# A change to a kernel

A Trainium2 kernel in raw Bass. Each change is traced through the code before it is run; then its result is given, and at the end why.

## The inputs

From the reference program:

~~~python
D_MODEL = 1024
BATCH = 1
SEQ = 512
DEPTH = 1
GRID_W = 64
CTX_LEN = 256
N_MIXERS = 2
N_A_LAYERS = (DEPTH + N_MIXERS - 1) // N_MIXERS
N_B_LAYERS = DEPTH // N_MIXERS
POOL_WINDOWS = (2, 4, 8, 16)
POOL_GROUPS = 4
POOL_GROUP_DIM = D_MODEL // POOL_GROUPS
NA_HEADS = 16
NA_HEAD_DIM = D_MODEL // NA_HEADS
WIN_H = 8
WIN_W = 16
COL_BAND = 2 * WIN_W
D_FF = 2816
CONV_W = 3
ADA_CHUNKS = 6
EPS = 1e-6
NEG_INF = -1e30
DEPTH_2 = 2
N_GDN_LAYERS = (DEPTH_2 + N_MIXERS - 1) // N_MIXERS
N_GLA_LAYERS = DEPTH_2 // N_MIXERS
CHUNK = 64
CONV_K = 4
GDN_HEADS = 8
GDN_DK = 128
GDN_DV = 256
GDN_KEY = GDN_HEADS * GDN_DK
GDN_VAL = GDN_HEADS * GDN_DV
GDN_QKV = 2 * GDN_KEY + GDN_VAL
GDN_IN = GDN_QKV + GDN_VAL + 2 * GDN_HEADS
GLA_HEADS = 4
GLA_DK = 128
GLA_DV = 256
GLA_KEY = GLA_HEADS * GLA_DK
GLA_VAL = GLA_HEADS * GLA_DV
GLA_RANK = 16
GLA_GATE_NORM = 16.0
GLA_IN = 2 * GLA_KEY + 2 * GLA_VAL + GLA_RANK
DEEP_ALPHA = (2.0 * DEPTH_2) ** 0.25
LN_EPS = 1e-5
RMS_EPS = 1e-6
def setup_inputs(seed=0):
    out = dict(first_inputs(seed))
    for name, value in second_inputs(seed + 1).items():
        if name != "x":
            out[name + "_2"] = value
    return out
def setup_inputs(seed=0):
    import zlib
    import numpy as np
    out = dict(_drawn_inputs(seed))
    spreads = {}
    factors = {'mix_pre_g': 3.259,
     'mix_post_g': 3.391,
     'ffn_pre_g': 2.707,
     'ffn_post_g': 3.387,
     'ffn_conv_b': 6.656,
     'gdn_norm_w_2': 8.0,
     'gla_b_gk_2': 6.773,
     'gla_norm_w_2': 8.0}
    for name, (base, spread) in spreads.items():
        noise = np.random.default_rng([zlib.crc32(name.encode()), seed]).standard_normal(out[name].shape)
        drawn = base * np.exp(spread * noise) if base else spread * noise
        out[name] = __import__('jax').numpy.asarray(drawn.astype(out[name].dtype))
    for name, factor in factors.items():
        out[name] = (out[name] * factor).astype(out[name].dtype)
    return out
~~~

## The kernel

This version passes the check below. Parts that the changes do not touch are left out, as marked.

~~~python
import concourse.bass as bass
from concourse import mybir
from concourse.alu_op_type import AluOpType as ALU
from contextlib import ExitStack
P = 128
T, D = 512, 1024
TT, KD = T // P, D // P
DFF = 2816
FC = DFF // P
POOL_GROUPS, POOL_WINDOWS = 4, (2, 4, 8, 16)
GDIM = D // POOL_GROUPS
BAND = P + 16
# ... lines 13 to 18 left out
EPS, LN_EPS = 1e-6, 1e-5
# ... lines 20 to 37 left out
NSCAL = 11
O_BANK = (6, 0, 2, 4)
GC, BSC, RK, RKI, KEG, KDS, VSC, GL, QA, QS, GLOG = range(NSCAL)
# ... lines 41 to 46 left out
def build(nc, a, out, debug=None):
# ... lines 48 to 70 left out
    scal = at("scal", CONST + 5920, [NSCAL, TT, H])
    stat = at("stat", CONST + 7328, [8, 8])
# ... lines 73 to 166 left out
    with ExitStack() as ctx:
        ps = ctx.enter_context(nc.psum_tensor("ps", [P, 8, 512], f32))
        made = {}
        def S(name):
            if name not in made:
                made[name] = ctx.enter_context(nc.semaphore(name))
            return made[name]
# ... lines 174 to 313 left out
        def _(pool):
# ... lines 315 to 343 left out
            nc.gpsimd.memset(tinv[:], 0.0).then_inc(S("tinv_zero"), 1)
            def mask_rows(i):
                pool.wait_ge(gc_read[i // 2], 16)
                nc.gpsimd.tensor_tensor(attn[:, i], attn[:, i], mask_add[:].unsqueeze(1).broadcast_to([P, H, P]), ALU.add)\
                    .then_inc(S("rows_masked"), 1)
            pool.wait_ge(S("gates_ready"), 1)
            mask_rows(0)
            mask_rows(1)
            low(U_GIN + 3, 0, wh[:, 1, :], wl[:, 1, :])
            mask_rows(2)
            mask_rows(3)
            low(U_GIN + 4, 1, wh[:, 0, :], wl[:, 0, :])
            with pool.Fori(U_GIN // 2 + 3, END_GOUT // 2) as i:
                low_pair(i, True)
            low(END_GOUT, 0, wh_gout[:], wl_end[:])
            low(U_LIN, 1, wh[:, 1, :], wl[:, 1, :])
            with pool.Fori(U_LIN // 2 + 1, UNITS // 2) as i:
                low_pair(i)
            pool.wait_ge(hi_done, UNITS)
            nc.gpsimd.tensor_tensor(wl_last[:], raw[:, (UNITS - 1) % 2, :], wh_last[:].bitcast(f32), ALU.subtract)\
                .then_inc(unit_split, 1)
        @block.scalar
        def _(act):
            def high(u, s, nth, w=None, used=None):
                act.wait_ge(raw_full[s], (nth + 1) * 16)
                if not (isinstance(u, int) and u < 2):
                    act.wait_ge(w_used, u - 1 if used is None else used)
                nc.scalar.activation(wh[:, s if w is None else w, :], raw[:, s, :], ACT.Copy).then_inc(hi_done, 1)
            def high_at(first, i, s, crossed=False):
                slot = (first + s) % 2
                high(first + s + i * 2, slot, i + (first + s) // 2, 1 - slot if crossed else slot)
            def high_end(u, hi):
                act.wait_ge(raw_full[u % 2], (u // 2 + 1) * 16)
                nc.scalar.activation(hi, raw[:, u % 2, :], ACT.Copy).then_inc(hi_done, 1)
                high(u + 1, (u + 1) % 2, (u + 1) // 2, w_slot(u + 1), u - 1)
            sums = [0]
            def scratch_free():
                if sums[0]:
                    act.wait_ge(S("squares_summed"), sums[0])
                sums[0] += 1
# ... lines 384 to 393 stand in the diff
                nc.scalar.activation(xth[:, :, tt * P:(tt + 1) * P],
                                     bank2(b).rearrange("p (k n) -> p k n", n=P), ACT.Copy).then_inc(S("parts_hi"), 1)
            def square_sum_about(tt):
                scratch_free()
                nc.scalar.activation(junk_ln[:], xres[:, tt, :], ACT.Square, bias=mv[:, tt, 0:1], accum_out=mv[:, tt, 1:2])\
                    .then_inc(S("squares_summed"), 1)
            def layer_norm_sums(first, split=None):
                for tt in range(TT):
                    act.wait_ge(S("ln_mean"), first + tt + 1)
                    square_sum_about(tt)
                    root(mv[:, tt, 1:2])
                    if split and tt >= 1:
                        split(tt - 1)
                if split:
                    split(TT - 1)
            def row(dst, src, name):
                act.dma_start(dst, src.partition_broadcast(P)).then_inc(S(name), 16)
            act.dma_start(rows[KD:KD + LH, 0, :], a["gla_b_gk_2"][0].rearrange("(k n) -> k n", n=P)).then_inc(S("rows_in"), 16)
            ada_cols = a["ada_b"][0].rearrange("(k n) -> k n", n=P)
            act.dma_start(rows[12:14, 0, :], a["gdn_norm_w_2"][0].rearrange("(k n) -> k n", n=P)).then_inc(S("rows_in"), 16)
            act.dma_start(rows[14:30, 0, :], ada_cols[0:2 * KD, :]).then_inc(S("rows_in"), 16)
            act.dma_start(rows[30:46, 0, :], ada_cols[3 * KD:5 * KD, :]).then_inc(S("rows_in"), 16)
            act.dma_start(rows[46:54, 0, :], a["mix_pre_g"][0].rearrange("(k n) -> k n", n=P)).then_inc(S("rows_in"), 16)
            act.dma_start(rows[54:62, 0, :], a["ffn_pre_g"][0].rearrange("(k n) -> k n", n=P)).then_inc(S("rows_in"), 16)
            cw = a["ffn_conv_w"][0].rearrange("j (k n) -> (j k) n", n=P)
            cb = a["ffn_conv_b"][0].rearrange("(k n) -> k n", n=P)
            nch = 2 * FC
            act.dma_start(rows[0:2 * nch, 1, :], cw[0:2 * nch, :]).then_inc(S("rows_in"), 16)
            act.dma_start(rows[0:nch, 2, :], cw[2 * nch:3 * nch, :]).then_inc(S("rows_in"), 16)
            act.dma_start(rows[nch:2 * nch, 2, :], cb).then_inc(S("rows_in"), 16)
            act.dma_start(rows[:, 3, :], a["gdn_conv_w_2"][0].rearrange("j (k n) -> (j k) n", n=P)).then_inc(S("rows_in"), 16)
            act.dma_start(vec_rows[0:1, :], a["pool_scale"]).then_inc(S("rows_in"), 16)
            act.dma_start(vec_rows[32:33, :], a["mix_post_g"]).then_inc(S("rows_in"), 16)
            act.dma_start(pool_band[:].rearrange("p g n -> p (g n)"), a["pool_band"]).then_inc(S("band_in"), 16)
            act.wait_ge(S("prepared"), 4)
            for half in range(2):
                c = 2 * D + half * 512
                act.dma_start(gate_bias[32 * half:32 * half + 1, 0:512], a["ada_b"][:, c:c + 512]).then_inc(S("post_in"), 16)
            act.wait_ge(S("rows_turned"), 1)
            nc.scalar.activation(c_col[:], ps[:, 6, 0:KD], ACT.Silu).then_inc(S("c_silu"), 1)
            for tt in range(TT):
                act.wait_ge(S("x_in"), 16 * TT)
                square_sum(junk[:], xres[:, tt, :], stat[:, 0, tt:tt + 1])
            root(stat[:, 0, 0:TT])
            act.wait_ge(S("inverse_done"), 1)
            for tt in range(TT):
                nc.scalar.activation(xn[:, tt, :], xres[:, tt, :], ACT.Copy, scale=stat[:, 0, tt:tt + 1]).then_inc(S("xn_done"), 1)
# ... lines 441 to 449 left out
            def norm_square(what, tt):
                act.wait_ge(S("y_mm") if what == "y" else S("x1_done"), tt + 1)
                square_sum(junk[:], bank2(mixed_bank(tt)) if what == "y" else xres[:, tt, :],
                           stat[:, 1 if what == "y" else 2, tt:tt + 1])
            def norm_root(what, tt):
                root(stat[:, 1 if what == "y" else 2, tt:tt + 1])
            def norm_scale(tt):
                act.wait_ge(S("inverse_done"), 2 + NORM_ORDER.index(("u", tt)))
                act.wait_ge(S("pool_mm"), POOL_GROUPS + KD)
                nc.scalar.activation(xn[:, tt, :], xres[:, tt, :], ACT.Copy, scale=stat[:, 2, tt:tt + 1]).then_inc(S("xn_done"), 1)
# ... lines 460 to 489 left out
            for k in range(0, KD, 2):
                nc.scalar.activation(pooled[:, k + 1, :], pooled[:, k + 1, :], ACT.Identity, scale=mod_cols[:, SC2, k + 1:k + 2],
                                     bias=mod_cols[:, SH2, k + 1:k + 2]).then_inc(S("pooled_written"), 1)
# ... lines 493 to 499 left out
            def conv_middle(i, s, sub):
# ... lines 501 to 507 left out
                nc.scalar.activation(conv_out[:, s, sub, :], ps[:, 2 * s + sub, :], ACT.Identity,
                                     scale=conv_taps[:, 0, ds(chunk + 2 * FC, 1)],
                                     bias=conv_taps[:, 1, ds(chunk + 2 * FC, 1)]).then_inc(S("conv_mid"), 1)
# ... lines 511 to 535 left out
                .then_inc(S("masks_in"), 16)
            with act.Fori(0, DOWN // 2 - 1) as i:
                for s in range(2):
                    high_at(U_DOWN + 2, i, s)
            high_end(END_DOWN, wh_down[:])
            for tt in range(TT):
                act.wait_ge(S("proj_mm"), tt + 1)
                square_sum(junk_f[:], bank2(2 * tt), stat[:, 3, tt:tt + 1])
                root(stat[:, 3, tt:tt + 1])
                if tt >= 1:
                    parts_high(0, tt - 1, 2 * (tt - 1))
            parts_high(0, TT - 1, 2 * (TT - 1))
            high(U_GIN + 1, (U_GIN + 1) % 2, (U_GIN + 1) // 2, w_slot(U_GIN + 1))
            act.wait_ge(S("x2_done"), TT)
            for tt in range(TT):
                act.dma_start(x_spill[tt * P:(tt + 1) * P, :], xres[:, tt, :]).then_inc(S("x_spilled"), 16)
            row(alog_dt[:, 0, :], a["gdn_a_log_2"][0], "alog_in")
            row(alog_dt[:, 1, :], a["gdn_dt_bias_2"][0], "alog_in")
            def high_gin(n):
                high(U_GIN + n, (U_GIN + n) % 2, (U_GIN + n) // 2, w_slot(U_GIN + n))
            def conv_first(n, sub):
                piece = 2 * n + sub
                if sub == 0:
                    act.wait_ge(S("qkv_half"), n + 1)
                else:
                    act.wait_ge(w_used, U_GIN + n + 1)
                if n >= 9:
                    act.wait_ge(S("v_turned"), 2 * (n - 8))
                act.wait_ge(S("conv_silu"), max(piece - 1, 0))
                act.wait_ge(S("cols_done"), 3)
                ch = (8, 0, 16)[min(n // 4, 2)] + 2 * (n % 4 if n < 8 else n - 8) + sub
                nc.scalar.activation(conv_v[:, sub, :], ps[:, piece_bank(piece), :], ACT.Copy,
                                     scale=gdn_taps[:, 3, ch:ch + 1]).then_inc(S("tap3"), 1)
            def silu(n, sub):
                act.wait_ge(S("qkv_conv"), 2 * n + sub + 1)
                dst = qkt[:, 1 - n // 4, 2 * (n % 4) + sub, :] if n < 8 else conv_v[:, sub, :]
                nc.scalar.activation(dst, conv_v[:, sub, :], ACT.Silu).then_inc(S("conv_silu"), 1)
            def square(n):
                act.wait_ge(S("conv_silu"), 2 * n + 2)
                nc.scalar.activation(squares[:, n], qkt[:, 1 - n // 4, 2 * (n % 4):2 * (n % 4) + 2, :], ACT.Square).then_inc(S("sq_done"), 1)
# ... lines 576 to 581 stand in the diff
                    dd = nc.scalar.activation(attn[:, i, h, :], attn[:, i, h, :], ACT.Exp, bias=scal[:, QA, i, h:h + 1])
                dd.then_inc(S("dec_exp"), 1)
            def prod_copy(i, level):
                act.wait_ge(S("p1_mm"), 4 * (i // 2) + i % 2 + 1 + (2 if level == 6 else 0))
                p1 = bank2(4 + 2 * (i % 2)).rearrange("p (h n) -> p h n", n=P)
                if level == 6:
                    nc.scalar.activation(prods[i % 2][64:128, :, 0:64], p1[64:128, :, 0:64], ACT.Copy).then_inc(S("prod_done"), 1)
                else:
                    nc.scalar.activation(prods[i % 2][:, :, 0:32], p1[:, :, 0:32], ACT.Copy).then_inc(S("prod_done"), 1)
            act.wait_ge(S("ba_mm"), 1)
            act.wait_ge(S("parts_lo"), 1 * TT)
            nc.scalar.activation(ba_cols[:], ps[:, 3, :], ACT.Copy).then_inc(S("ba_exp"), 1)
            conv_first(0, 0)
            act.wait_ge(S("ba_ready"), 1)
            nc.scalar.activation(ba_tmp[:, 0], ba_tmp[:, 0], ACT.Exp, scale=-1.0).then_inc(S("ba_exp"), 1)
            nc.scalar.activation(ba_tmp[:, 2], ba_tmp[:, 2], ACT.Exp).then_inc(S("ba_exp"), 1)
            act.wait_ge(S("ba_exp"), 3)
            nc.scalar.activation(ba_tmp[:, 2], ba_tmp[:, 2], ACT.Ln, bias=1.0).then_inc(S("ba_exp"), 1)
            act.wait_ge(S("alog_in"), 48)
            nc.scalar.activation(alog_dt[:, 0, :], alog_dt[:, 0, :], ACT.Exp).then_inc(S("ba_exp"), 1)
            silu(0, 0)
            act.wait_ge(S("gc_mm"), 1)
            nc.scalar.activation(gc_turned[0:TT * H, :], ps[0:TT * H, 7, 128:256], ACT.Copy).then_inc(S("gc_turned"), 1)
            act.wait_ge(S("gc_turned"), 1)
            act.dma_start(gc_rows, gc_turned[0:TT * H, :]).then_inc(S("gc_written"), 16)
            conv_first(0, 1)
            high_gin(2)
            act.wait_ge(S("gc_written"), 16)
            for half in range(2):
                q = slice(half * TT * H // 2, (half + 1) * TT * H // 2)
                act.dma_start(attn[:, 2 * half:2 * half + 2].rearrange("p t h c -> p (t h c)"),
                              gc_rows[q, :].rearrange("q c -> (q c)").partition_broadcast(P)).then_inc(gc_read[half], 16)
            silu(0, 1)
            conv_first(1, 0)
            silu(1, 0)
            act.wait_ge(S("gc_ready"), 1)
            nc.scalar.activation(scal[:, KEG], scal[:, GC], ACT.Exp).then_inc(S("gc_exp"), 1)
            nc.scalar.activation(scal[:, KDS], scal[:, KDS], ACT.Exp).then_inc(S("gc_exp"), 1)
            nc.scalar.activation(scal[:, GL], ps[:, 7, 96:128].rearrange("p (t h) -> p t h", h=H), ACT.Exp).then_inc(S("gc_exp"), 1)
            def second(n):
                conv_first(n, 1)
                high_gin(n + 2)
                silu(n, 1)
            def first(n):
                conv_first(n, 0)
                silu(n, 0)
            conv_first(1, 1)
            high_gin(3)
            silu(1, 1)
            conv_first(2, 0)
            decay(0)
            decay(1)
            conv_first(2, 1)
# ... lines 635 to 641 stand in the diff
            conv_first(3, 1)
            silu(3, 0)
            high_gin(5)
            silu(3, 1)
# ... lines 646 to 652 stand in the diff
                square(n)
            first(8)
            second(8)
            sums_copy(2)
            first(9)
            second(9)
            root(scal[:, QS].rearrange("p t h -> p (t h)"))
            first(10)
            second(10)
            conv_first(11, 0)
            silu(11, 0)
            for i in (0, 1):
                prod_copy(i, 5)
            second(11)
            conv_first(12, 0)
            for i in (0, 1):
                prod_copy(i, 6)
            silu(12, 0)
            second(12)
            conv_first(13, 0)
            silu(13, 0)
            for i in (2, 3):
                prod_copy(i, 5)
            second(13)
            conv_first(14, 0)
            for i in (2, 3):
                prod_copy(i, 6)
            silu(14, 0)
            second(14)
            conv_first(15, 0)
            silu(15, 0)
            def first_output(h):
                act.wait_ge(S("o_mm"), h + 1)
                square_sum(junk_o[:], ps[:, 4 + h % 2, 0:DV], coef[:, 0, 0, h:h + 1])
                act.wait_ge(S("kv_mm"), h + 1)
                nc.scalar.activation(val[:, 0, h, :], ps[:, 4 + h % 2, 0:DV], ACT.Copy).then_inc(S("o_copied"), 1)
            def first_state(h):
                act.wait_ge(S("kv_mm"), h + 1)
                nc.scalar.activation(state[:, h, :], ps[:, 6 + h % 2, 0:DV], ACT.Copy).then_inc(S("s_done"), 1)
            first_output(0)
            conv_first(15, 1)
# ... lines 694 to 701 left out
            def new_values(n):
                act.wait_ge(S("sv_mm"), n - H + 1)
                nc.scalar.activation(val[:, n // H, n % H, :], ps[:, 2 + n % 2, 0:DV], ACT.Copy, scale=scal[:, VSC, n // H, n % H:n % H + 1])\
# ... lines 705 to 720 left out
            root(coef[:, 1].rearrange("p t h -> p (t h)"))
# ... lines 722 to 776 left out
            for h in range(LH):
                act.wait_ge(S("gk_mm"), h + 1)
                nc.scalar.activation(zg[:, h, :], ps[:, 4 + h, :], ACT.Identity, bias=bgk_norm[:, h:h + 1]).then_inc(S("gk_z"), 1)
# ... lines 780 to 782 left out
            nc.scalar.activation(eg2[:], eg2[:], ACT.Ln, bias=1.0).then_inc(S("gk_exp"), 1)
# ... lines 784 to 814 left out
            def output_squares(tt):
                for h in range(LH):
                    act.wait_ge(S("lo_mm"), tt * LH + (h | 1) + 1)
                    square_sum(junk_g[:], ps[:, O_BANK[tt] + h // 2, (h % 2) * DV:(h % 2 + 1) * DV], stat[:, 4 + tt, h:h + 1])
                root(stat[:, 4 + tt, 0:LH])
# ... lines 820 to 832 left out
        def _(v):
# ... lines 834 to 838 left out
            roots = [0]
            def inv_root(x, total, eps, count):
                v.wait_ge(S("squares_summed"), count)
                V.tensor_scalar(x, x, 1.0 / total, eps, ALU.mult, ALU.add).then_inc(S("mean_done"), 1)
                inverse(x)
            def inverse(x):
                roots[0] += 1
                v.wait_ge(S("root_done"), roots[0])
# ... lines 847 to 874 left out
            def ada_sum(j):
# ... lines 876 to 878 left out
                if j == 2:
                    v.wait_ge(S("post_in"), 32)
                    V.tensor_tensor(ada_part[:, j % 2, :], ps[:, j % 2, :], gate_bias[:, 0:512], ALU.add).then_inc(S("ada_summed"), 1)
# ... lines 882 to 885 left out
            def mod_col(j, b, which, gain=None):
                v.wait_ge(S("mod_mm"), j + 1)
                out, bias = mod_cols[:, which, :], cond_cols[:, which, :]
                if gain is None:
                    V.tensor_tensor(out, ps[:, b, 0:KD], bias, ALU.add).then_inc(S("mods_done"), 1)
                else:
                    V.scalar_tensor_tensor(out, ps[:, b, 0:KD], 1.0, bias, ALU.add, ALU.add).then_inc(S("cols_done"), 1)
                    v.wait_ge(S("cols_done"), 9 if which == SC1 else 12)
                    V.tensor_tensor(out, out, cond_cols[:, gain, :], ALU.mult).then_inc(S("mods_done"), 1)
            def norm(what, tt):
                inv_root(stat[:, 1 if what == "y" else 2, tt:tt + 1], D, EPS, TT + NORM_ORDER.index((what, tt)) + 1)
            def add_mixed(tt):
                y = bank2(mixed_bank(tt))
                V.scalar_tensor_tensor(y, y, stat[:, 1, tt:tt + 1], g1_row[:], ALU.mult, ALU.mult).then_inc(S("scaled"), 1)
                own("scaled")
                V.tensor_tensor(xres[:, tt, :], xres[:, tt, :], y, ALU.add).then_inc(S("x1_done"), 1)
# ... lines 902 to 905 left out
            inv_root(stat[:, 0, 0:TT], D, EPS, TT)
# ... lines 907 to 920 left out
            for cb in range(KD):
# ... lines 922 to 924 left out
                V.scalar_tensor_tensor(pooled[:, cb, :], band_sum[:, cb // 2, :], mod_cols[:, SH1, cb:cb + 1], pooled[:, cb, :],
                                       ALU.mult, ALU.add).then_inc(S("pooled_ready"), 1)
# ... lines 927 to 952 left out
            def modulated(k):
                V.tensor_scalar(pooled[:, k, :], pooled[:, k, :], mod_cols[:, SC2, k:k + 1], mod_cols[:, SH2, k:k + 1],
                                ALU.mult, ALU.add).then_inc(S("pooled_ready"), 1)
# ... lines 956 to 962 left out
            def up_taps(i, s, sub):
# ... lines 964 to 966 left out
                V.scalar_tensor_tensor(dst[:, 1:T], src[:, 0:T - 1], conv_taps[:, 0, ds(chunk, 1)], dst[:, 1:T],
                                       ALU.mult, ALU.add).then_inc(S("conv_left"), 1)
                v.wait_ge(S("conv_left"), i * 4 + 2 * s + sub + 1)
                V.scalar_tensor_tensor(dst[:, 0:T - 1], src[:, 1:T], conv_taps[:, 1, ds(chunk, 1)], dst[:, 0:T - 1],
                                       ALU.mult, ALU.add).then_inc(S("conv_done"), 1)
# ... lines 972 to 991 left out
            def gate_sum(k):
# ... lines 993 to 999 left out
                V.scalar_tensor_tensor(g2_acc[:], ada[:, u % ADA_SLOTS, k % 2, :], c_col[:, k:k + 1], g2_acc[:], ALU.mult, ALU.add)\
# ... lines 1001 to 1019 left out
            up_taps(UP // 2 - 1, 0, 1)
            act_parts(0)
            act_parts(1)
            up_taps(UP // 2 - 1, 1, 0)
            up_taps(UP // 2 - 1, 1, 1)
            up_product(UP // 2 - 1, 0)
            up_product(UP // 2 - 1, 1)
            v.wait_ge(S("act_done"), 2 + FC)
            for u in range(2, DOWN):
                act_parts(u)
            v.wait_ge(S("masks_in"), 64)
            V.memset(ba_w[:, :, 2 * H:32], 0.0).then_inc(S("padded"), 1)
            for tt in range(TT):
                inv_root(stat[:, 3, tt:tt + 1], D, EPS, 3 * TT + tt + 1)
                V.scalar_tensor_tensor(f_scaled[:, tt, :], bank2(2 * tt), stat[:, 3, tt:tt + 1], g2_row[:],
                                       ALU.mult, ALU.mult).then_inc(S("scaled"), 1)
                own("scaled")
                V.tensor_tensor(xres[:, tt, :], xres[:, tt, :], f_scaled[:, tt, :], ALU.add).then_inc(S("x2_done"), 1)
                if tt >= 1:
                    parts_low(0, tt - 1, 2 * (tt - 1))
            parts_low(0, TT - 1, 2 * (TT - 1))
            def th(x):
                return x.rearrange("p (t h) -> p t h", h=H)
            def taps(n, sub):
                piece = 2 * n + sub
                src, dst = ps[:, piece_bank(piece), :], conv_v[:, sub, :]
                ch = (8, 0, 16)[min(n // 4, 2)] + 2 * (n % 4 if n < 8 else n - 8) + sub
                v.wait_ge(S("tap3"), piece + 1)
                for j in (1, 2, 3):
                    if j > 1:
                        v.wait_ge(S("tap_mid"), piece * 2 + j - 1)
                    V.scalar_tensor_tensor(dst[:, j:T], src[:, 0:T - j], gdn_taps[:, 3 - j, ch:ch + 1], dst[:, j:T], ALU.mult, ALU.add)\
                        .then_inc(S("qkv_conv") if j == 3 else S("tap_mid"), 1)
            count = [0]
            def step(ins):
                count[0] += 1
                ins.then_inc(S("vec_step"), 1)
                v.wait_ge(S("vec_step"), count[0])
            def key_diagonal(c):
                i, g = cell(c)
                v.wait_ge(S("kk_mm"), c + 1)
# ... lines 1061 to 1070 stand in the diff
                                ps[:, 6, :].rearrange("p (t c j) -> p t j c", c=4, j=32)[:, :, 0:2, :], EPS, None, ALU.add)\
                    .then_inc(S("mean_done"), 1)
            def key_factors(half):
                roots[0] += 1
                v.wait_ge(S("root_done"), roots[0])
                hs = slice(4 * half, 4 * half + 4)
                step(V.reciprocal(scal[:, RK, :, hs], scal[:, RKI, :, hs]))
                step(V.tensor_tensor(scal[:, VSC, :, hs], ba_tmp[:, 0, :, hs], scal[:, RK, :, hs], ALU.mult))
                step(V.scalar_tensor_tensor(scal[:, BSC, :, hs], scal[:, VSC, :, hs], -1.0, scal[:, RK, :, hs], ALU.mult, ALU.mult))
                step(V.tensor_tensor(scal[:, KDS, :, hs], scal[:, KDS, :, hs], scal[:, RK, :, hs], ALU.mult))
            def negated(c):
                i, g = cell(c)
                v.wait_ge(S("kk_mm"), c + 1)
                v.wait_ge(S("dec_exp"), i + 1)
                for h in range(4 * g, 4 * g + 4):
                    nn = V.scalar_tensor_tensor(neg[:, i, h, :], ps[:, keys_bank(c), (h % 4) * P:(h % 4 + 1) * P],
                                                scal[:, BSC, i, h:h + 1], attn[:, i, h, :], ALU.mult, ALU.mult)
                nn.then_inc(S("neg_done"), 1)
            def substitute(first, last):
                for j in range(first, last - 1, -1):
                    n = 31 - j
                    prod = outer[:, 0:j * n].rearrange("p (r c) -> p r c", c=n)
                    done = 2 * (30 - j) + 1
                    v.wait_ge(S("diag_done"), done)
                    V.tensor_tensor(prod, diag[:, 0:j, j:j + 1].broadcast_to([P, j, n]), diag[:, j:j + 1, j + 1:32].broadcast_to([P, j, n]),
                                    ALU.mult).then_inc(S("diag_done"), 1)
                    v.wait_ge(S("diag_done"), done + 1)
                    V.tensor_tensor(diag[:, 0:j, j + 1:32], diag[:, 0:j, j + 1:32], prod, ALU.add).then_inc(S("diag_done"), 1)
            def attention(c):
                i, g = cell(c)
                v.wait_ge(S("kq_mm"), c + 1)
                for h in range(4 * g, 4 * g + 4):
                    at_ = V.scalar_tensor_tensor(attn[:, i, h, :], ps[:, cell_bank(16 + c), (h % 4) * P:(h % 4 + 1) * P],
                                                 scal[:, RK, i, h:h + 1], attn[:, i, h, :], ALU.mult, ALU.mult)
                at_.then_inc(S("attn_done"), 1)
            def values(h, half):
                v.wait_ge(S("v_turned"), 2 * h + half + 1)
                if h == 0:
                    v.wait_ge(S("ss_mm"), 1)
                V.tensor_tensor(val[:, 2 * half:2 * half + 2, h, :], ps[:, 3, :].rearrange("p (t n) -> p t n", n=DV),
                                scal[:, RKI, 2 * half:2 * half + 2, h:h + 1].broadcast_to([P, 2, DV]), ALU.mult).then_inc(S("val_done"), 1)
# ... lines 1112 to 1119 left out
                    v.wait_ge(S("p1_mm"), 4)
                V.transpose(turned_inv[0:32, i % 2, :, 0:32], tinv[0:32, i, :, 0:32])
                V.transpose(turned_inv[64:96, i % 2, :, 0:32], tinv[64:96, i, :, 64:96]).then_inc(S("yt_done"), 1)
            def turned_6(i):
                y = bank2(4 + 2 * (i % 2)).rearrange("p (h n) -> p h n", n=P)
                V.transpose(turned_inv[32:64, i % 2, :, 0:32], y[0:32, :, 32:64])
                V.transpose(turned_inv[32:64, i % 2, :, 32:64], tinv[32:64, i, :, 32:64]).then_inc(S("yt_done"), 1)
            def level_6(i):
                v.wait_ge(S("yy_mm"), 4 * (i // 2) + i % 2 + 3)
                y = bank2(4 + 2 * (i % 2)).rearrange("p (h n) -> p h n", n=P)
                V.tensor_copy(tinv[0:64, i, :, 64:128], y[0:64, :, 64:128]).then_inc(S("y_done"), 1)
            def keys_decayed(i):
                v.wait_ge(S("ktok_mm"), i + 1)
                V.tensor_tensor(kdec[:, i], bank2(4 + 2 * (i % 2)).rearrange("p (h n) -> p h n", n=P),
                                scal[:, KDS, i, :].unsqueeze(2).broadcast_to([P, H, P]), ALU.mult).then_inc(S("kdec_done"), 1)
            def solved_first(h, n):
                v.wait_ge(S("u_mm"), h + n)
                b, c = first_home(h)
                V.tensor_tensor(val[:, 0, h:h + n, :], ps[:, b, c.start:c.start + n * DV].rearrange("p (h n) -> p h n", n=DV),
                                scal[:, VSC, 0, h:h + n].unsqueeze(2).broadcast_to([P, n, DV]), ALU.mult).then_inc(S("u_done"), 1)
            v.wait_ge(S("masks_in"), 64)
            V.tensor_scalar(mask_add[:], tri[:], -1.0, 1e30, ALU.add, ALU.mult).then_inc(S("gates_ready"), 1)
            ba = ps[:, 6, 64:128].rearrange("p (t n) -> p t n", n=2 * H)
            v.wait_ge(S("ba_turned"), 1)
            v.wait_ge(S("alog_in"), 48)
            step(V.tensor_tensor(ba_tmp[:, 1], ba[:, :, H:2 * H], alog_dt[:, 1, :].unsqueeze(1).broadcast_to([P, TT, H]), ALU.add))
            step(V.tensor_copy(ba_tmp[:, 0], ba[:, :, 0:H]))
            V.scalar_tensor_tensor(ba_tmp[:, 2], ba_tmp[:, 1], -1.0, ba_tmp[:, 1], ALU.mult, ALU.min).then_inc(S("ba_ready"), 1)
            taps(0, 0)
            v.wait_ge(S("ba_exp"), 5)
            step(V.tensor_scalar(ba_tmp[:, 0], ba_tmp[:, 0], 1.0, None, ALU.add))
            step(V.scalar_tensor_tensor(ba_tmp[:, 3], ba_tmp[:, 1], 0.0, ba_tmp[:, 2], ALU.max, ALU.add))
            V.reciprocal(ba_tmp[:, 0], ba_tmp[:, 0]).then_inc(S("gates_ready"), 1)
            V.scalar_tensor_tensor(scal[:, GLOG], ba_tmp[:, 3], -1.0, alog_dt[:, 0, :].unsqueeze(1).broadcast_to([P, TT, H]),
                                   ALU.mult, ALU.mult).then_inc(S("glog_done"), 1)
            taps(0, 1)
            v.wait_ge(S("gc_mm"), 1)
            step(V.tensor_copy(scal[:, GC], th(ps[:, 7, 64:96])))
            step(V.tensor_scalar(scal[:, QA], scal[:, GC], -1.0, None, ALU.mult))
            V.tensor_tensor(scal[:, KDS], th(ps[:, 7, 96:128]), scal[:, GC], ALU.subtract).then_inc(S("gc_ready"), 1)
            taps(1, 0)
# ... lines 1161 to 1172 stand in the diff
            key_factors(0)
            negated(0)
            negated(1)
            taps(3, 1)
            negated(2)
            negated(3)
            taps(4, 0)
            key_diagonal(4)
            key_diagonal(5)
# ... lines 1182 to 1188 stand in the diff
                negated(c)
            taps(5, 1)
            taps(6, 0)
            v.wait_ge(S("diag_read"), 16)
            V.memset(diag[:].rearrange("p r c -> p (r c)")[:, 0:1024:33], 1.0).then_inc(S("diag_done"), 1)
            substitute(30, 22)
            taps(6, 1)
            substitute(21, 18)
            taps(7, 0)
            substitute(17, 14)
            taps(7, 1)
            attention(0)
            substitute(13, 12)
            taps(8, 0)
            substitute(11, 10)
            taps(8, 1)
            attention(1)
            attention(2)
            values(0, 0)
            values(0, 1)
            taps(9, 0)
            substitute(9, 8)
            taps(9, 1)
            query_sums()
            attention(3)
            attention(4)
            values(1, 0)
            substitute(7, 6)
            values(1, 1)
            taps(10, 0)
            substitute(5, 1)
            attention(5)
            roots[0] += 1
            v.wait_ge(S("root_done"), roots[0])
            step(V.reciprocal(scal[:, QA], scal[:, QS]))
            step(V.tensor_scalar(scal[:, QS], scal[:, QA], KEY_SCALE, None, ALU.mult))
            step(V.scalar_tensor_tensor(scal[:, QA], scal[:, QA], KEY_SCALE * KEY_SCALE / DV, scal[:, QA], ALU.mult, ALU.mult))
            taps(10, 1)
            attention(6)
            attention(7)
            values(2, 0)
# ... lines 1230 to 1271 left out
            def new_state(i, h):
# ... lines 1273 to 1277 left out
                else:
                    V.scalar_tensor_tensor(state[:, h, :], state[:, h, :], scal[:, GL, i, h:h + 1], kv, ALU.mult, ALU.add)\
                        .then_inc(S("s_done"), 1)
            def join_outputs(i, h):
                n = i * H + h
                v.wait_ge(S("o_copied"), n + 1)
                V.scalar_tensor_tensor(val[:, i, h, :], ps[:, 4 + n % 2, 0:DV], scal[:, KEG, i, h:h + 1], val[:, i, h, :], ALU.mult, ALU.add)\
                    .then_inc(S("o_joined"), 1)
            def rest_of(i, h):
                m = (i - 1) * H + h
                v.wait_ge(S("ks_mm"), m + 1)
                V.scalar_tensor_tensor(val[:, i, h, :], ps[:, m % 2, 0:DV], scal[:, KEG, i, h:h + 1], val[:, i, h, :],
# ... lines 1290 to 1309 left out
            step(V.tensor_tensor(coef[:, 1], coef[:, 0], scal[:, QA], ALU.mult))
            V.tensor_scalar(coef[:, 1], coef[:, 1], EPS, None, ALU.add).then_inc(S("mean_done"), 1)
            roots[0] += 1
            v.wait_ge(S("root_done"), roots[0])
            step(V.reciprocal(coef[:, 2], coef[:, 1]))
            V.tensor_tensor(coef[:, 3], coef[:, 2], scal[:, QS], ALU.mult).then_inc(S("coef_done"), 1)
# ... lines 1316 to 1323 left out
            def layer_norm(stage, name, summed, banks, split=None, halved=None):
                def residual(tt):
                    v.wait_ge(S("proj_mm"), stage * TT + tt + 1)
                    V.scalar_tensor_tensor(xres[:, tt, :], xres[:, tt, :], ALPHA, bank2(banks[tt]), ALU.mult, ALU.add,
# ... lines 1328 to 1330 left out
                def residual_halves(tt):
                    for half in range(2):
                        c = slice(half * 512, half * 512 + 512)
                        v.wait_ge(S("proj_mm"), stage * TT + tt + 1 + half)
                        V.scalar_tensor_tensor(xres[:, tt, c], xres[:, tt, c], ALPHA, ps[:, banks[tt] + half, :], ALU.mult, ALU.add,
# ... lines 1336 to 1338 left out
                    V.tensor_scalar(mv[:, tt, 0:1], mv[:, TT, 0:1], mv[:, TT, 1:2], -1.0 / D, ALU.add, ALU.mult).then_inc(S("ln_mean"), 1)
                def mean(tt):
                    V.tensor_scalar(mv[:, tt, 0:1], mv[:, tt, 0:1], -1.0 / D, None, ALU.mult).then_inc(S("ln_mean"), 1)
                def centre(tt):
                    own("ln_mean")
                    V.scalar_tensor_tensor(centred[:, tt % 2, :], xres[:, tt, :], mv[:, tt, 0:1], ln_gb[:, 0, :],
                                           ALU.add, ALU.mult).then_inc(S("ln_step"), 1)
                    v.wait_ge(S("squares_summed"), summed + tt + 1)
                    V.tensor_scalar(mv[:, tt, 1:2], mv[:, tt, 1:2], 1.0 / D, LN_EPS, ALU.mult, ALU.add).then_inc(S("mean_done"), 1)
                def scale(tt):
                    inverse(mv[:, tt, 1:2])
                    own("ln_step")
                    for c in (slice(0, 512), slice(512, D)) if tt == halved else (slice(0, D),):
                        V.scalar_tensor_tensor(xres[:, tt, c], centred[:, tt % 2, c], mv[:, tt, 1:2], ln_gb[:, 1, c],
                                               ALU.mult, ALU.add).then_inc(S(name + "_done"), 1)
# ... lines 1354 to 1367 left out
            step(V.memset(attn_g[:], 1.0))
            step(V.memset(attn_g[:].rearrange("p h (t c) -> p h t c", c=P)[:, :, :, 0:1], 0.0))
# ... lines 1370 to 1372 left out
            step(V.scalar_tensor_tensor(eg2[:], zg[:], 0.0, eg2[:], ALU.min, ALU.subtract))
            v.wait_ge(unit_split, U_LIN + 4)
            step(V.tensor_tensor_scan(bg[:].rearrange(flat), attn_g[:].rearrange(flat), eg2[:].rearrange(flat), 0.0, ALU.mult, ALU.add))
            step(V.memset(attn_g[:], 0.0))
# ... lines 1377 to 1425 left out
            for tt in range(TT - 1):
                for h in range(LH):
# ... lines 1428 to 1432 left out
                    else:
                        v.wait_ge(S("st_done"), n - LH + 1)
                        V.scalar_tensor_tensor(states[:, tt, h, :], states[:, tt - 1, h, :], glast_exp[:, h, tt:tt + 1], kv,
                                               ALU.mult, ALU.add).then_inc(S("st_done"), 1)
            gate_weight_pair(TT - 1)
            def output_gate(tt):
                inv_root(stat[:, 4 + tt, 0:LH], DV, EPS, 5 * TT + TT * H + (tt + 1) * LH)
                v.wait_ge(S("lgate_done"), LIN_GATE // 2 + TT)
                for h in range(LH):
                    og = V.scalar_tensor_tensor(gg[:, tt, h, :], ps[:, O_BANK[tt] + h // 2, (h % 2) * DV:(h % 2 + 1) * DV],
                                                stat[:, 4 + tt, h:h + 1], gg[:, tt, h, :], ALU.mult, ALU.mult)
# ... lines 1444 to 1453 left out
        def _(pe):
# ... lines 1455 to 1724 left out
            def chunk(n, sub, *between, end=()):
# ... lines 1726 to 1731 left out
                mm = col_chunk(w_slot(U_GIN + n), sub, ps[:, piece_bank(piece), :],
                               lambda k: [step() for at_k, step in between if at_k == k])
                mm.then_inc(S("qkv_half") if sub == 0 else w_used, 1)
                for step in end:
                    step()
# ... lines 1737 to 1747 left out
            def turn_query_sums():
                pe.wait_ge(S("sums_copied"), 1)
                for tt in range(TT):
                    mm = turn(ps[:, 6, tok(tt)], sum_rows[:, tok(tt)])
                mm.then_inc(S("ss_mm"), 1)
            def keys_keys(c):
                i, g = cell(c)
                if c == 0:
                    pe.wait_ge(S("gc_exp"), 3)
                elif c >= 4:
                    pe.wait_ge(S("neg_done"), c - 3)
                pe.wait_ge(S("conv_silu"), 4 * g + 4)
                for h in range(4 * g, 4 * g + 4):
                    mm = X.matmul(ps[:, keys_bank(c), (h % 4) * P:(h % 4 + 1) * P], qkt[:, 1, h, tok(i)], qkt[:, 1, h, tok(i)],
                                  start=True, stop=True)
                mm.then_inc(S("kk_mm"), 1)
            def keys_queries(c):
                i, g = cell(c)
                if c < 3:
                    pe.wait_ge(S("neg_done"), c + 6)
                else:
                    pe.wait_ge(S("attn_done"), c - 2)
                pe.wait_ge(S("conv_silu"), 4 * g + 12)
                for h in range(4 * g, 4 * g + 4):
                    mm = X.matmul(ps[:, cell_bank(16 + c), (h % 4) * P:(h % 4 + 1) * P], qkt[:, 1, h, tok(i)], qkt[:, 0, h, tok(i)],
                                  start=True, stop=True)
                mm.then_inc(S("kq_mm"), 1)
            def turn_values(h, half):
                pe.wait_ge(S("conv_silu"), 16 + 2 * h + 2)
                if h or half:
                    pe.wait_ge(S("val_done"), 2 * h + half)
                for tt in (2 * half, 2 * half + 1):
                    for sub in range(2):
                        o = (tt % 2) * DV + sub * P
                        mm = turn(ps[:, 3, o:o + P], conv_v[:, sub, tok(tt)])
                mm.then_inc(S("v_turned"), 1)
            def head2(b, h):
                return ps[:, b + h // 4, (h % 4) * P:(h % 4 + 1) * P]
            def level_first(i, level):
                if level == 5:
# ... lines 1788 to 1794 stand in the diff
                n = 4 * (i // 2) + i % 2 + (3 if level == 6 else 1)
                pe.wait_ge(S("yt_done"), n)
                for h in range(H):
                    o = head2(4 + 2 * (i % 2), h)
                    if level == 6:
                        mm = X.matmul(o[64:128, 0:64], neg[0:64, i, h, 64:128], turned_inv[0:64, i % 2, h, 0:64], start=True, stop=True)
                    else:
                        for r in (slice(0, 64), slice(64, 128)):
                            k = slice(r.start, r.start + 32)
                            mm = X.matmul(o[r, 0:32], neg[k, i, h, r], turned_inv[k, i % 2, h, 0:32], start=True, stop=True)
                mm.then_inc(S("p1_mm"), 1)
            def level_second(i, level):
                n = 4 * (i // 2) + i % 2 + (3 if level == 6 else 1)
                pe.wait_ge(S("prod_done"), n)
                for h in range(H):
                    o = head2(4 + 2 * (i % 2), h)
                    if level == 6:
                        mm = X.matmul(o[0:64, 64:128], prods[i % 2][64:128, h, 0:64], tinv[64:128, i, h, 64:128], start=True, stop=True)
                    else:
                        for r in (slice(0, 64), slice(64, 128)):
                            m, n = slice(r.start, r.start + 32), slice(r.start + 32, r.stop)
                            mm = X.matmul(o[m, n], prods[i % 2][r, h, 0:32], tinv[r, i, h, n], start=True, stop=True)
                mm.then_inc(S("yy_mm"), 1)
            def turn_keys_of(i):
                pe.wait_ge(S("y_done"), 4 * (i // 2) + i % 2 + 3)
                for h in range(H):
                    mm = turn(head2(4 + 2 * (i % 2), h), qkt[:, 1, h, tok(i)])
                mm.then_inc(S("ktok_mm"), 1)
            def solve_first(h):
                b, c = first_home(h)
                pe.wait_ge(S("val_done"), 2 * h + 1 if h < H - 1 else 2 * H)
                pe.wait_ge(S("y_done"), 8)
                if 4 <= h < H - 1:
                    pe.wait_ge(S("kdec_done"), 3)
                X.matmul(ps[:, b, c], tinv[:, 0, h, :], val[:, 0, h, :], start=True, stop=True).then_inc(S("u_mm"), 1)
            def do(f, *args):
                return lambda: f(*args)
            def both(f, i, *level):
                return lambda: (f(i, *level), f(i + 1, *level))
            def outputs(i, h):
                n = i * H + h
# ... lines 1836 to 1856 left out
            glog = scal[:, GLOG].rearrange("p t h -> p (t h)")
# ... lines 1858 to 2117 left out
~~~

## The check

Each version is built for the chip and then run in the instruction-level simulator with its race detector on. The run must end, and the outputs must be finite and agree with the reference within bounds. A version can fail by a data race, a semaphore race, a deadlock, NaN or inf, wrong values, a read of memory that it has not written, or a refusal by the build. The simulator fills memory that was never written with NaN and refuses most reads of bytes that still belong to an earlier tile.

## Change 1, to the kernel above

~~~diff
--- before.py
+++ after.py
@@ -384,10 +384,10 @@
             def square_sum(scratch, x, total):
                 scratch_free()
                 nc.scalar.activation(scratch, x, ACT.Square, accum_out=total).then_inc(S("squares_summed"), 1)
-            roots = [0]
+            means = [0]
             def root(x):
-                roots[0] += 1
-                act.wait_ge(S("mean_done"), roots[0])
+                means[0] += 1
+                act.wait_ge(S("mean_done"), means[0])
                 nc.scalar.activation(x, x, ACT.Sqrt).then_inc(S("root_done"), 1)
             def parts_high(stage, tt, b):
                 act.wait_ge(S("turned"), (stage + 1) * TT + tt + 1)
@@ -576,6 +576,10 @@
             def sums_copy(n):
                 act.wait_ge(S("ss_mm"), 1)
                 nc.scalar.activation(sum_rows[:], ps[:, 6, :], ACT.Copy).then_inc(S("sums_copied"), 1)
+            def key_root(half):
+                act.wait_ge(S("keys_summed"), 4 * half + 4)
+                sums = scal[:, RKI, :, 4 * half:4 * half + 4]
+                nc.scalar.activation(sums, sums, ACT.Sqrt, bias=stat[:, 0, 7:8]).then_inc(S("root_done"), 1)
             def decay(i):
                 act.wait_ge(S("rows_masked"), i + 1)
                 for h in range(H):
@@ -635,7 +639,7 @@
             high_gin(4)
             silu(2, 0)
             silu(2, 1)
-            root(scal[:, RKI, :, 0:4])
+            key_root(0)
             conv_first(3, 0)
             decay(2)
             decay(3)
@@ -646,7 +650,7 @@
             first(4)
             second(4)
             square(4)
-            root(scal[:, RKI, :, 4:8])
+            key_root(1)
             for n in range(5, 8):
                 first(n)
                 second(n)
@@ -1061,10 +1065,8 @@
                 for h in range(4 * g, 4 * g + 4):
                     dd = V.scalar_tensor_tensor(junk_d[:, h % 4], ps[:, keys_bank(c), (h % 4) * P:(h % 4 + 1) * P], 1.0, ident[:],
                                                 ALU.mult, ALU.mult, accum_out=scal[:, RKI, i, h:h + 1])
-                step(dd)
-            def key_sums(half):
-                V.tensor_scalar(scal[:, RKI, :, 4 * half:4 * half + 4], scal[:, RKI, :, 4 * half:4 * half + 4], EPS, None, ALU.add)\
-                    .then_inc(S("mean_done"), 1)
+                dd.then_inc(S("keys_summed"), 1)
+                v.wait_ge(S("keys_summed"), c + 1)
             def query_sums():
                 v.wait_ge(S("ss_mm"), 2)
                 V.tensor_scalar(scal[:, QS].rearrange("p t (j c) -> p t j c", c=4),
@@ -1161,12 +1163,12 @@
             v.wait_ge(S("gates_ready"), 1)
             taps(1, 1)
             taps(2, 0)
+            V.memset(stat[:, 0, 7:8], EPS)
             key_diagonal(0)
             key_diagonal(1)
             taps(2, 1)
             key_diagonal(2)
             key_diagonal(3)
-            key_sums(0)
             taps(3, 0)
             v.wait_ge(S("gc_exp"), 3)
             v.wait_ge(S("gates_ready"), 2)
@@ -1182,7 +1184,6 @@
             taps(4, 1)
             key_diagonal(6)
             key_diagonal(7)
-            key_sums(1)
             taps(5, 0)
             key_factors(1)
             for c in range(4, 8):
@@ -1788,7 +1789,7 @@
                     if i == 0:
                         pe.wait_ge(S("attn_done"), 8)
                     elif i == 1:
-                        pe.wait_ge(S("mean_done"), 1 + 2 * TT + TT + 3)
+                        pe.wait_ge(S("mean_done"), 1 + 2 * TT + TT + 1)
                         pe.wait_ge(S("gc_exp"), 3)
                     else:
                         pe.wait_ge(S("kdec_done"), i - 1)
~~~

### Trace

1. The diff, hunk by hunk.
- Scalar block: the counter `roots` becomes `means`. It counts waits on `mean_done`, and `root` still increments `root_done`.
- Scalar block: new `key_root(half)` waits on `keys_summed`, reads and writes `scal[:, RKI, :, 4*half:4*half+4]`, and takes bias `stat[:, 0, 7:8]`.
- Scalar stream: `root(scal[:, RKI, :, 0:4])` becomes `key_root(0)`.
- Scalar stream: `root(scal[:, RKI, :, 4:8])` becomes `key_root(1)`.
- Vector block: `key_diagonal` replaces `step(dd)` (semaphore `vec_step`) with an increment of `keys_summed` and a wait for `c + 1`. `key_sums`, with its `mean_done` increment, is removed.
- Vector stream: `V.memset(stat[:, 0, 7:8], EPS)` is added and the call `key_sums(0)` removed.
- Vector stream: the call `key_sums(1)` is removed.
- PE block: the threshold in `level_first(1, 5)` goes from `1 + 2 * TT + TT + 3` to `1 + 2 * TT + TT + 1`.

2. The counter rename. `root` does `means[0] += 1` and then waits `mean_done` at `means[0]`. Does any printed scalar line still use `roots`? The printed scalar code calls only `root(...)`. The vector block has its own `roots = [0]`, which is a separate local. The name closes on the printed lines.

3. `mean_done` by count, TT = 4. Increments come from `inv_root`: one for `stat[:, 0, 0:TT]`, eight for the y and u norms, four for `stat[:, 3, ...]`. That makes 13. Before, `key_sums(0)` gave 14, `key_sums(1)` 15 and `query_sums` 16. Now `query_sums` gives 14. On the scalar side `root` has run 1 + 8 + 4 = 13 times before the keys. The two `key_root` calls leave `means` alone, so `root(scal[:, QS])` waits for 14, which `query_sums` supplies. The later uses (the `coef[:, 1]` root, the layer norms, `output_gate`) each pair one increment with one call, so they shift together.

4. The PE threshold. It was 13 + 3 = 16, the value after `query_sums`, and is now 13 + 1 = 14, again the value after `query_sums`. `level_first(1, 5)` writes banks 6 and 7 through `head2(4 + 2 * (i % 2), h)`, and `query_sums` reads bank 6. Value 14 cannot be reached earlier, because 13 is the total before it and no other increment now lies between. That protection is intact. Other waits on `mean_done` in left-out lines cannot be checked.

5. `root_done` by count. The scalar engine gives 13 before the keys, `key_root(0)` 14, `key_root(1)` 15 and the query root 16. The vector `roots[0]` is 13, then `key_factors(0)` waits 14, `key_factors(1)` waits 15, and the explicit `roots[0] += 1` before `V.reciprocal(scal[:, QA], scal[:, QS])` waits 16. Each wait is met only by its own root, since all increments come from one engine in queue order.

6. `keys_summed` by count. `key_diagonal(0)` increments to 1 and waits 1. `key_diagonal(3)` reaches 4, `key_diagonal(4)` reaches 5 and `key_diagonal(7)` reaches 8. `key_root(0)` waits `4 * 0 + 4` = 4 and `key_root(1)` waits 8. Is 4 exactly half 0? The removed code ran `key_sums(0)` on heads 0:4 right after diagonals 0 to 3, and `negated` for 0 to 3 follows `key_factors(0)`. `cell` is left out, but `keys_keys` starts c >= 4 at `neg_done >= c - 3`, which pairs cells 4..7 with the second group. All eight increments come from the vector engine, and each is followed by a wait for its own value, so none can be confused with another.

7. Does one increment per cell cover all four `accum_out` columns? The loop leaves `dd` as the last head's instruction, on which the increment sits. The Trainium skill page on PSUM states that VectorE queues are strict FIFO, and the VectorE page says the next op does not start until the pipe empties (one that is not held starts earlier), while warning that this DRAIN is not a data-visibility fence for a same-engine read. The reader here is ScalarE, behind the semaphore of a later completed instruction, not a back-to-back vector read. Within the vector engine the self-wait `v.wait_ge(S("keys_summed"), c + 1)` replaces the one in `step`, so reuse of `junk_d` by the next cell is still ordered. `negated` has the same form, with `nn.then_inc` on the last of four.

8. `vec_step`. `step` increments and waits on its own `count[0]`. Removing eight calls removes both the increments and the counts, so later waits stay matched. No printed line of another engine waits on `vec_step`.

9. The memset, which carries no increment. Who reads column 7, and is it ordered? Only `key_root` reads it, after `keys_summed >= 4`. The memset sits before `key_diagonal(0)` on the vector queue, with sixteen vector instructions between it and the increment to 4, and four self-waits. Even the value 1 is raised by an instruction that started after it, and `key_diagonal(0)` waits on `kk_mm` in between. In the FIFO of that engine the constant has been written before the value 4 appears. `key_root(1)` waits for 8, later still.

10. Is column 7 free? `stat` is `[8, 8]`, row 0. Printed uses of row 0 are `0:TT` and `tt:tt + 1` with tt at most 3, so columns 0 to 3. Rows 1, 2, 3 and 4 + tt hold the other sums, none beyond column 3. `scal` takes 11 * 4 * 8 * 4 = 1408 bytes from CONST + 5920 and ends at CONST + 7328, where `stat` begins, so the two do not overlap. No printed write touches column 7 between the memset and `key_root(1)`. Left-out lines might, but none is shown.

11. Operands of `key_root`. Bias is a [P, 1] fp32 column, and the Trainium skill page on ScalarE gives `func(scale * in + bias)` with a per-partition pointer bias, applied before the function. So the result is sqrt(sum + EPS), the value that the old add followed by Sqrt gave. `stat` columns already serve as `scale=` operands, so shape and dtype fit. The memset fills all 128 partitions, so no partition reads NaN. The input and output pattern [P, 4, 4] is the one the old `root` took.

12. Write and read conflicts on `RKI`. `key_root(0)` rewrites heads 0:4. The vector engine goes on to `taps(3, 0)` and reads `RKI` first in `key_factors(0)`, after `root_done` 14. `key_diagonal(4)` writes heads 4:8, disjoint bytes, and comes later. `key_root(1)` rewrites 4:8 before `key_factors(1)` waits 15. `values` reads both halves, after both waits.

13. Deadlock. `key_root(0)` sits after `silu(2, 1)`. Its supplier `key_diagonal(3)` stands where `key_sums(0)` followed directly, after `taps(2, 1)`, whose `tap3` is issued by `conv_first(2, 1)` before the root. `key_root(1)` depends on diagonals 6 and 7, just after `taps(4, 1)`, fed by `second(4)` ahead of it. The root order on both engines is unchanged, and no cycle is added.

14. Weighing. Counts on `mean_done`, `root_done`, `keys_summed` and the PE threshold agree, and the arithmetic is equal. The riskiest new access is the ScalarE read of `stat[:, 0, 7:8]`, closed by `act.wait_ge(S("keys_summed"), 4 * half + 4)` behind vector instructions queued after the memset. The remaining doubt is a left-out use of `mean_done` or of that column. The forecast is that the version passes.

Verdict before the run: it passes the check (chance of passing: 88 in 100).

### Result

The version passed the check.

## Why change 1 passed

A near version deadlocked:

~~~text
DeadlockException: Deadlock detected!
simulate(): machine quiescent with 22 timeline(s) still parked — deadlock:
  core 0 I-1199: parked on SemWait { wait: SyncWait { sync_type: semaphore, id: 182, ant_name: Some("p1_mm"), wait_mode: sem_ge_imm, wait_value: Some(2), wait_reg: None }, receive_overhead_ns: 8 }
  core 0 I-3025: parked on SemWait { wait: SyncWait { sync_type: semaphore, id: 168, ant_name: Some("tap3"), wait_mode: sem_ge_imm, wait_value: Some(24), wait_reg: None }, receive_overhead_ns: 7 }
[cut]
~~~

From that version to this one:

~~~diff
--- before.py
+++ after.py
@@ -1790,5 +1790,5 @@
                         pe.wait_ge(S("attn_done"), 8)
                     elif i == 1:
-                        pe.wait_ge(S("mean_done"), 1 + 2 * TT + TT + 3)
+                        pe.wait_ge(S("mean_done"), 1 + 2 * TT + TT + 1)
                         pe.wait_ge(S("gc_exp"), 3)
                     else:
~~~

The easiest place to break is the PE wait in `level_first(1, 5)`, because `mean_done` is a running total shared by many sites. With TT = 4, `inv_root` raises it 1 + 8 + 4 = 13 times before the keys. The removed `key_sums` calls used to make 14 and 15, and `query_sums` made 16. Now `query_sums` makes 14, and `1 + 2 * TT + TT + 1` is 14. That still means that vector has finished reading bank 6 before PE overwrites banks 6 and 7.

The near version kept `+ 3`, so PE waited for 16. The next printed increment, on `coef[:, 1]`, comes far later in the vector stream and itself depends on work behind the stalled PE. The message fits. The parked `p1_mm` wait for 2 is `prod_copy(1, 5)`, since 4 * 0 + 1 + 1 = 2, and only `level_first(1, 5)` supplies the second increment. The parked `tap3` wait for 24 is `taps(11, 1)`, piece 23; its `conv_first(11, 1)` is inside `second(11)`, which scalar issues after that `prod_copy`. The PE wait itself is not in the printed lines, so naming it is likely, though the one-line difference pins it. The rule, from the code: a threshold on a cumulative semaphore must drop by the number of increments removed before it.

On a chip. No chip run of this version is shown, and a pass in the simulator leaves that open.

The trace in hindsight. Step 4 decided it: it recounted 16 and 14 and tied both to `query_sums` and bank 6. Step 9 is false in its count: "sixteen vector instructions between it and the increment to 4, and four self-waits". `taps(2, 1)` also lies there, so three taps and fifteen diagonal instructions, 18 in all, stand between the memset and the one that raises 4, with three `keys_summed` self-waits before it. The order still holds in the checker. The memset carries no semaphore, and no step showed its completion beyond queue order and the pipe drain; the pass settles that for the simulator only. Steps 4, 10 and 14 left unseen uses of `mean_done` and column 7 open; the pass shows none that fails the check. Step 6 inferred `cell` from `keys_keys`, which does not support it: `neg_done >= c - 3` only makes cell c wait for `negated(c - 4)` and says nothing of head groups. The old place of `key_sums(0)`, right after diagonals 0 to 3, is what supports 4 as half 0.

To carry over. When increments of a cumulative semaphore are removed, recompute every later constant threshold on it, on every engine, and check that the new value still names the same event.
